# A change to a kernel

A Trainium2 kernel in Tile for eight cores. Each change is traced through the code before it is run; then its result is given, and at the end why.

## The inputs

From the reference program:

~~~python
D_MODEL = 1024
BATCH = 1
SEQ = 128
DEPTH = 2
DEC_BATCH = 1
DEC_SEQ = 1024
PAST_LEN = 128
GRID_W = 64
N_HEADS = 8
N_KV_HEADS = 2
HEAD_DIM = 64
ATTN_WIDTH = N_HEADS * HEAD_DIM
KV_WIDTH = N_KV_HEADS * HEAD_DIM
POOL_WIDTH = D_MODEL - ATTN_WIDTH
POOL_WINDOWS = (2, 4, 8, 16)
N_POOL_GROUPS = len(POOL_WINDOWS)
POOL_GROUP = POOL_WIDTH // N_POOL_GROUPS
FOURIER_WIDTH = D_MODEL // 4
N_FOURIER_GROUPS = 4
FOURIER_GROUP = FOURIER_WIDTH // N_FOURIER_GROUPS
CONV_WIDTH = D_MODEL - FOURIER_WIDTH
CONV_K = 3
D_FF = 2816
FFN_CONV_K = 3
ROPE_THETA = 10000.0
Q_BLOCK = 128
LN_EPS = 1e-6
RMS_EPS = 1e-6
N_EVEN = (DEPTH + 1) // 2
N_ODD = DEPTH // 2
N_ATTN_LAYERS = N_EVEN
IN_EVEN = ATTN_WIDTH + 2 * KV_WIDTH + POOL_WIDTH
IN_ODD = 3 * CONV_WIDTH + FOURIER_WIDTH
DEEPNORM_ALPHA = (2 * DEPTH) ** 0.25
DEEPNORM_BETA = (8 * DEPTH) ** -0.25
kernel_name = 'hybrid_diffusion_prefix_trunk_step'
_drawn_inputs = setup_float32
def setup_float32(seed: int = 0) -> dict:
    key = jax.random.key(0)
    ks = iter(jax.random.split(key, 32))
    def nrm(shape, scale):
        return jax.random.normal(next(ks), shape, jnp.float32) * scale
    D = D_MODEL
    return {
        'x_prompt': nrm((BATCH, SEQ, D), 1.0),
        'x_sample': nrm((DEC_BATCH, DEC_SEQ, D), 1.0),
        'cache_k': nrm((DEC_BATCH, N_ATTN_LAYERS, PAST_LEN, N_KV_HEADS, HEAD_DIM), 1.0),
        'cache_v': nrm((DEC_BATCH, N_ATTN_LAYERS, PAST_LEN, N_KV_HEADS, HEAD_DIM), 1.0),
        'c': nrm((DEC_BATCH, D), 1.0),
        'c_ctx': nrm((D,), 1.0),
        'w_ada': nrm((DEPTH, D, 6 * D), D ** -0.5),
        'b_ada': nrm((DEPTH, 6 * D), 0.02),
        'w_in_even': nrm((N_EVEN, D, IN_EVEN), D ** -0.5),
        'q_norm_g': 1.0 + nrm((N_EVEN, HEAD_DIM), 0.02),
        'k_norm_g': 1.0 + nrm((N_EVEN, HEAD_DIM), 0.02),
        'w_pool': nrm((N_EVEN, N_POOL_GROUPS, POOL_GROUP, POOL_GROUP), POOL_GROUP ** -0.5),
        'pool_scale': 1.0 + nrm((N_EVEN, POOL_WIDTH), 0.02),
        'w_in_odd': nrm((N_ODD, D, IN_ODD), D ** -0.5),
        'conv_w': nrm((N_ODD, CONV_K, CONV_WIDTH), CONV_K ** -0.5),
        'conv_b': nrm((N_ODD, CONV_WIDTH), 0.02),
        'w_out': nrm((DEPTH, D, D), D ** -0.5 * DEEPNORM_BETA),
        'w_up': nrm((DEPTH, D, 2 * D_FF), D ** -0.5),
        'ffn_conv_w': nrm((DEPTH, FFN_CONV_K, D_FF), FFN_CONV_K ** -0.5),
        'ffn_conv_b': nrm((DEPTH, D_FF), 0.02),
        'w_down': nrm((DEPTH, D_FF, D), D_FF ** -0.5 * DEEPNORM_BETA),
        'ln_g': 1.0 + nrm((DEPTH, 2, D), 0.02),
        'ln_b': nrm((DEPTH, 2, D), 0.02),
    }
def setup_float32(seed=0):
    import zlib
    import numpy as np
    out = dict(_drawn_inputs(seed))
    spreads = {}
    factors = {'cache_k': 8.0,
     'cache_v': 8.0,
     'q_norm_g': 8.0,
     'pool_scale': 25.532,
     'conv_b': 8.0,
     'ffn_conv_b': 8.0}
    for name, (base, spread) in spreads.items():
        noise = np.random.default_rng([zlib.crc32(name.encode()), seed]).standard_normal(out[name].shape)
        drawn = base * np.exp(spread * noise) if base else spread * noise
        out[name] = __import__('jax').numpy.asarray(drawn.astype(out[name].dtype))
    for name, factor in factors.items():
        out[name] = (out[name] * factor).astype(out[name].dtype)
    return out
def setup_inputs():
    return {k: jnp.asarray(v).astype(jnp.bfloat16) for k, v in setup_float32(0).items()}
~~~

## The kernel

This version passes the check below. Parts that the changes do not touch are left out, as marked.

~~~python
import math
from contextlib import ExitStack
import ml_dtypes
import numpy as np
from concourse import bass, mybir
from concourse.libnrt import (
    PhysicalAddress,
    get_dma_mask_from_physical,
    logical_to_physical_core_id,
)
from concourse.kernels.custom_comms.operand import DstId, remote_transfer
BF = mybir.dt.bfloat16
# ... lines 13 to 15 left out
AX = mybir.AxisListType
ds = bass.ds
NP_BF = ml_dtypes.bfloat16
ALL = [list(range(8))]
ALPHA = 4.0 ** 0.25
NT = 144
# ... lines 22 to 29 left out
def _consts():
    ident = np.eye(128)
# ... lines 32 to 96 left out
def kernel(tc, ins, outs):
    nc = tc.nc
    y_prompt, y_sample, out_k, out_v = outs
    pid = nc.partition_id()
    par = pid % 2
# ... lines 102 to 106 left out
    with es:
        P = es.enter_context(tc.sbuf_pool(name="persist", bufs=1))
        W = es.enter_context(tc.sbuf_pool(name="weights", bufs=1))
        T = es.enter_context(tc.sbuf_pool(name="temps", bufs=2))
# ... lines 111 to 113 left out
        def mm(tag=None):
            if tag is None:
                bank[0] = (bank[0] + 1) % 8
                tag = "mb" if split_banks[0] and bank[0] in (1, 4, 7) else "mm"
            return PS.tile([128, 512], F32, name=tag, tag=tag, bufs=5 if tag == "mm" else 3)
# ... lines 119 to 124 left out
        def warm(n, dep):
            w = mm()
            in_order([dep] + [nc.tensor.matmul(w[:], ident, ck[:, 0:512], start=True, stop=True) for _ in range(n)])
        loads = []
        def load(out, in_, eng=None, pace=True):
            i = (eng or nc.sync).dma_start(out=out, in_=in_)
            if pace:
                if len(loads) >= 3:
                    tc.add_manual_dep(
                        i.ins, loads[-3].ins.name,
                        mybir.DependencyInfo(mybir.DependencyClass.Sync, mybir.DependencyReason.DATA),
                        reason="pace weight loads",
                    )
                loads.append(i)
            return i
        V, A, G, E = nc.vector, nc.scalar, nc.gpsimd, nc.tensor
# ... lines 141 to 146 left out
        ident, perm = ck[:, 0:128], ck[:, 128:256]
# ... lines 148 to 155 left out
        win0 = W.tile([128, 8, 1280], BF, name="win0", tag="B")
# ... lines 157 to 180 left out
        cTv = cT[:].rearrange("p (c k) -> p k c", c=2)
        ada = P.tile([128, 96, 2], F32, name="ada")
        def ada_mine(nm, w, nblk):
            p = mm()
            pv = p[:, 0:2 * nblk].rearrange("p (b c) -> p b c", c=2)
            for j in range(nblk):
                for k in range(8):
                    E.matmul(pv[:, j, :], w[:, k, j * 128:j * 128 + 128], cTv[:, k, :], start=(k == 0), stop=(k == 7))
            mine = P.tile([128, 2 * nblk], F32, name=f"ada_m{nm}")
            return mine, V.tensor_copy(mine[:], p[:, 0:2 * nblk])
        def gather(ev, mine):
            with tc.collective(replica_groups=ALL, shared_outs=[ev[:]], sems=1) as c:
                (rs,) = c.sems
                inc = c.remote_dma_broadcast_einops(ev[:], mine[:], remote_sem=rs, repeat="R p f -> S p R f")
                c.wait_inc(rs, inc, acquire=[ev[:]])
# ... lines 196 to 198 left out
        def after(i, dep):
            tc.add_manual_dep(
                i.ins, dep.ins.name,
                mybir.DependencyInfo(mybir.DependencyClass.Sync, mybir.DependencyReason.DATA), reason="behind the exchange")
            return i
# ... lines 204 to 208 left out
        bn_t = tab[:, 256:1408].rearrange("p (t g n) -> p t g n", t=2, g=4)
# ... lines 210 to 221 left out
        def load_out(l, tag, dep=None):
# ... lines 223 to 225 left out
            if dep is not None:
                after(i, dep)
            if l == 0:
                for half in range(2):
                    load(w[half * 64:half * 64 + 64, 0:4, :], d[half * 256:half * 256 + 256, :].rearrange("(j p) c -> p j c", p=64))
            else:
# ... lines 232 to 238 stand in the diff
                pr = [None, None]
# ... lines 240 to 254 stand in the diff
        front = ExitStack()
        front.enter_context(tc.manual_schedule(engines={mybir.EngineType.PE, mybir.EngineType.DVE}))
        xh1 = P.tile([128, 1024], BF, name="xh1", tag="xh1")
        xh2 = P.tile([48, 1024], BF, name="xh2", tag="mT")
        prm = P.tile([128, 3, 128], F32, name="prm")
# ... lines 260 to 298 left out
        b_ada_t = P.tile([128, 96], F32, name="b_ada_t")
        V.tensor_copy(b_ada_t[:], pt[:, 0:96])
        ln_apply(xh2, x2, 48, 1)
        u0 = P.tile([128, 8, 176], BF, name="u0", tag="u")
# ... lines 303 to 319 left out
        def mod_v(k):
            V.tensor_scalar(u0[:, k, 0:128], pa[:, k, :], mod(0, 1, k, 0), mod(0, 0, k, 0), op0=ALU.mult, op1=ALU.add)
        for k in (0, 1, 3, 4, 6):
            A.activation(u0[:, k, 0:128], pa[:, k, :], ACT.Identity, scale=mod(0, 1, k, 0), bias=mod(0, 0, k, 0))
        small_mod(0, 32, 1)
        for k in (2, 5, 7):
            mod_v(k)
# ... lines 327 to 341 stand in the diff
                n = self.n
                sq = T.tile([128, 288], BF, name="rsq", tag="rsq")
                A.activation(sq[:, 0:n], p[:, 0:n], ACT.Square)
                ms = mm()
                E.matmul(ms[:, 0:n], blkones, sq[:, 0:n], start=True, stop=True)
# ... lines 347 to 353 stand in the diff
                kn = T.tile([128, 288], BF, name="rkn", tag="rkn")
                V.scalar_tensor_tensor(kn[:, 0:n], self.p[:, 0:n], self.g, rst[:, 0:n], op0=ALU.mult, op1=ALU.mult)
                self.kn = kn
                return kn
            def rope(self):
                nb = self.nb
                knv = self.kn[:, 0:nb * NT].rearrange("p (b n) -> p b n", n=NT)[:, :, 0:128]
                pr = mm()
                prv = pr[:, 0:nb * 128].rearrange("p (b n) -> p b n", n=128)
                E.matmul(prv, perm, knv, start=True, stop=True)
                t1 = T.tile([128, 2, 128], BF, name="rt1", tag="rt1")
                t2 = T.tile([128, 2, 128], BF, name="rt2", tag="rt2", bufs=1)
                cb = cos_t.unsqueeze(1).broadcast_to([128, nb, 128])
                sb = sin_t.unsqueeze(1).broadcast_to([128, nb, 128])
# ... lines 368 to 380 stand in the diff
            for k in range(8):
                c0 = 768 + g * 128
                E.matmul(pp[:, 0:176], win0[:, k, c0:c0 + 128], u0[:, k, :], start=(k == 0), stop=(k == 7))
            return pp
        qg = [P.tile([128, 4, 128], BF, name=f"qg{g}") for g in range(2)]
# ... lines 386 to 389 left out
        def q_finish(b2, rq, t1, t2):
            for hh in range(2):
                sl = slice(hh * 64, hh * 64 + 64)
                qv = qg[b2][0:64].rearrange("p (b e) n -> p b e n", e=2)[:, :, hh, :]
                i = V.tensor_tensor(qv[:, :, 0:128], t1[sl, :, :], t2[sl, :, :], op=ALU.add)
                qpv = qp[b2][0:64].rearrange("p (b e n) -> p b e n", e=2, n=16)[:, :, hh, :]
                V.tensor_copy(qpv, rq.kn[sl, 0:288].rearrange("p (b n) -> p b n", n=NT)[:, :, 128:144])
            return i
        pk = mm()
        for k in (0, 1, 2, 3, 4, 5, 6, 7):
            E.matmul(pk[:, 0:NT], win0[:, k, 512:640], u0[:, k, 0:NT], start=(k == 0), stop=(k == 7))
# ... lines 401 to 420 stand in the diff
        rq0.norm()
# ... lines 422 to 428 stand in the diff
        r1_ = rq1.rope()
        q_finish(1, rq1, *r1_)
        pp3 = pool_proj(3)
        A.activation(pT[:, 2, :], pp2[:, 0:176], ACT.Copy)
        A.activation(pT[:, 3, :], pp3[:, 0:176], ACT.Copy)
        after(load(wada2[:, :, 0:256], ins["w_ada"][0, :, ds(pid * 512 + 2048, 256)].rearrange("(k p) c -> p k c", p=128)), kv_i)
        load(wada2[:, :, 256:512], ins["w_ada"][0, :, ds(pid * 512 + 2304, 256)].rearrange("(k p) c -> p k c", p=128))
        for kh in range(3):
# ... lines 437 to 446 left out
        vaug = P.tile([128, 10, 2, 128], BF, name="vaug", tag="e2")
        G.memset(vaug[:, :, 0, 64:128], 1.0)
        G.memset(vaug[:, :, 1, 0:64], 1.0)
        ctxk = P.tile([128, 2, 128], BF, name="ctxk")
# ... lines 451 to 456 left out
        kp = P.tile([128, 2, 128], BF, name="kp")
        vpT = P.tile([128, 128], BF, name="vpT")
# ... lines 459 to 464 left out
        def s_ctx(g):
            pcx = mm("mb")
            for j in range(4):
                E.matmul(pcx[:, j * 128:j * 128 + 128], qg[g][0:128, j, 0:128], ctxk[0:128, g, :], start=True, stop=True)
# ... lines 469 to 475 stand in the diff
            E.matmul(pp[0:64, 0:128], qp[g][0:128, :], kp[0:128, g, :], start=True, stop=True)
            V.tensor_reduce(mxp[:, g:g + 1], pp[0:64, 0:128], axis=AX.X, op=ALU.max)
        def max_cols(g):
            gs = slice(g * 4, g * 4 + 4)
            V.tensor_reduce(mxs[:, gs], mx3[:, gs, :], axis=AX.X, op=ALU.max)
            V.tensor_scalar(mng[:, gs], mxs[:, gs], -1.0, None, op0=ALU.mult)
# ... lines 482 to 488 left out
        def max_row_prompt(g):
            V.tensor_scalar(mnp[:, g:g + 1], mxp[:, g:g + 1], -1.0, None, op0=ALU.mult)
            pm2 = mm()
            E.matmul(pm2[0:1, 0:64], mnp[:, g:g + 1], ident[0:64, 0:64], start=True, stop=True)
            V.tensor_copy(qp[g][64:65, :], pm2[0:1, 0:64])
# ... lines 494 to 499 stand in the diff
        def pool_out(g):
            po = mm()
            E.matmul(po[:, 0:NT], za[:, g, :], bn_t[:, 0, g, :], start=True, stop=False)
            E.matmul(po[:, 0:NT], zb[:, g, :], bn_t[0:48, 1, g, :], start=False, stop=True)
            A.activation(mT[:, 4 + g, :], po[:, 0:NT], ACT.Copy, scale=pscale[:, g:g + 1])
        pza = mm()
        for g in range(4):
            E.matmul(pza[:, g * 128:g * 128 + 128], pT[:, g, 0:128], wpool[:, g, :], start=True, stop=True)
# ... lines 508 to 532 stand in the diff
        E.transpose(pc[:, 128:256], vpT[:], ident)
        A.activation(okv[:].rearrange("p a n -> p (a n)"), pc[:, 0:256], ACT.Copy)
        for g in range(2):
# ... lines 536 to 542 stand in the diff
            return pt
        def pv_tile(po, g, kt, pt):
            E.matmul(po[:], vaug[:, kt, g, :], pt[:], start=(kt == 0), stop=(kt == 8))
        def normalise(g, po):
            o0, s0 = (0, 64) if g == 0 else (64, 0)
            rc = T.tile([128, 512], F32, name="rc", tag="rc", bufs=1)
            for h in range(2):
                hs = slice(h * 256, h * 256 + 256)
                A.activation(rc[o0:o0 + 64, hs], po[s0:s0 + 64, hs], ACT.Ln)
                A.activation(rc[o0:o0 + 64, hs], rc[o0:o0 + 64, hs], ACT.Exp, scale=-1.0)
                V.tensor_tensor(
                    mT[o0:o0 + 64, h * 2:h * 2 + 2, 0:128], po[o0:o0 + 64, hs].rearrange("p (j n) -> p j n", j=2),
                    rc[o0:o0 + 64, hs].rearrange("p (j n) -> p j n", j=2), op=ALU.mult)
        def prompt_attention(g):
# ... lines 557 to 561 left out
            po = mm()
            E.matmul(po[:, 0:64], vaug[:, 9, g, :], pt[:], start=True, stop=True)
            rc = T.tile([128, 64], F32, name="rc2", tag="rc2", bufs=1)
# ... lines 565 to 569 left out
        po = mm()
        last = None
        for kt in range(4):
            pt = st_tile(0, kt)
            s_chunk(1, *chunks.pop(0))
# ... lines 575 to 598 stand in the diff
        G.tensor_copy(ident_f[:], ident)
        lg = prm[:, 2, 0:32].rearrange("p (i k) -> p i k", k=8)
        lb = prm[:, 2, 32:64].rearrange("p (i k) -> p i k", k=8)
# ... lines 602 to 609 left out
            G.tensor_scalar(lnc[:, :, :, j], kcs[:, src], f / 1024, None, op0=ALU.mult)
        for j in (0, 4):
# ... lines 612 to 618 stand in the diff
            if kt == 5:
                max_cols(1)
            if kt == 6:
# ... lines 622 to 630 stand in the diff
            pt = st_tile(1, kt)
# ... lines 632 to 650 stand in the diff
        G.tensor_tensor(lnk[:, 5, :], ksum[:, 3, :], ksum[:, 3, :], op=ALU.mult)
        G.tensor_tensor(lnk[:, 5, :], ksum[:, 4, :], lnk[:, 5, :], op=ALU.subtract)
        G.tensor_scalar(lnk[:, 5, :], lnk[:, 5, :], 0.0, 1e-6, op0=ALU.max, op1=ALU.add)
        lna = P.tile([128, 2, 4, 8], F32, name="lna")
        G.tensor_scalar(lna[:], prm[:, 2, 0:64].rearrange("p (a i k) -> p a i k", a=2, k=8), ALPHA, None, op0=ALU.mult)
# ... lines 656 to 662 stand in the diff
            G.tensor_tensor(Fc[:, li, :, :, 1], scv, lb[:, li, :].unsqueeze(2).broadcast_to([128, 8, 2]), op=ALU.mult)
# ... lines 664 to 674 stand in the diff
        coefr = P.tile([96, 144], BF, name="coefr")
        front.close()
# ... lines 677 to 680 left out
        def send(c, sem, plan):
            for arm in tc.SwitchCoreId([mybir.EngineType.Pool], n=128):
# ... lines 683 to 685 left out
                for d, s, t, n, ph in sorted(items, key=lambda it: bin(get_dma_mask_from_physical(arm.pa.phys, it[4])).count("1")):
# ... lines 687 to 689 left out
                    tr.append(remote_transfer(dst_ids=[DstId(rid=pa.rid, pnc=pa.pnc)], dma_engine_mask=m, remote_sem=sem.sem, src=s, dst=t))
                c.remote_dma_fused(tr)
        split_banks[0] = True
        last_stat = [None]
# ... lines 694 to 709 left out
        vv = lambda: T.tile([128, 2], F32, name="lnv", tag="lnv", bufs=24)
        def rstd(v, bias, power, out=None):
            l_ = vv()
            nc.scalar.activation(l_[:], v, ACT.Ln, bias=bias)
            r_ = vv() if out is None else out
            nc.scalar.activation(r_[:], l_[:], ACT.Exp, scale=power)
            return r_
# ... lines 717 to 726 stand in the diff
            stt, tt = nc.vector.scalar_tensor_tensor, nc.vector.tensor_tensor
            v1 = vv()
            stt(v1[:], m, -1.0, m, op0=ALU.mult, op1=ALU.mult)
            tt(v1[:], v1[:], S1, op=ALU.add)
# ... lines 731 to 749 left out
            R = vv()
# ... lines 751 to 780 left out
        def residual(li, y, r1, mr1, alx):
# ... lines 782 to 786 left out
            for h in range(2):
                hs = slice(h * 4, h * 4 + 4)
# ... lines 789 to 798 left out
        def out_proj(l, mT, alx, li):
# ... lines 800 to 812 left out
            for m in range(8):
                if m not in ps:
                    ps[m] = mm()
                    part(m, 0, n1)
# ... lines 817 to 822 stand in the diff
            nc.vector.tensor_copy(eg[:, :, 1:2], uo[:, :, ds(par * 15 + 128, 1)])
            upeer = P.tile([128, 8, NT], BF, name=f"upeer{l}", tag="upeer")
# ... lines 825 to 830 left out
            with tc.collective(replica_groups=ALL, shared_outs=[upeer[:], ueL[:], ueR[:]], sems=1, alternate_barrier_sems=True) as c:
                (rs,) = c.sems
                send(c, rs, plan)
                c.wait_inc(rs, 16, acquire=[upeer[:], ueL[:], ueR[:]])
# ... lines 835 to 838 left out
            def gmm(p, b, s):
                ci, off = b // 4, (b % 4) * 128
# ... lines 841 to 845 left out
                gmm(early[b], b, 0)
            nc.vector.tensor_copy(U[:, :, 1, 1:129], upeer[:, :, 0:128])
# ... lines 848 to 853 stand in the diff
                e1 = T.tile([128, 8, 4], BF, name="e1", tag="e1")
                nc.vector.tensor_scalar(e1[:, :, 0:2], ueL[:], mL[:, 6 + s:7 + s], None, op0=ALU.mult)
                nc.vector.scalar_tensor_tensor(U[:, :, s, 0:131:130], oth[:, :, 127:144:16], last, e1[:, :, 0:2], op0=ALU.mult, op1=ALU.add)
                nc.vector.tensor_scalar(e1[:, :, 2:4], ueR[:], mL[:, 8 + s:9 + s], None, op0=ALU.mult)
                nc.vector.scalar_tensor_tensor(U[:, :, s, 129:148:18], oth[:, :, 0:129:128], first, e1[:, :, 2:4], op0=ALU.mult, op1=ALU.add)
            h = P.tile([128, 11, 2, NT], BF, name="h", tag="e1")
            for b in range(11):
                ci, off = b // 4, (b % 4) * 128
# ... lines 862 to 875 left out
                nc.vector.scalar_tensor_tensor(t0[:, 1:295], pa[:, 2:296], wv(2), t0[:, 1:295], op0=ALU.mult, op1=ALU.add)
                sl = T.tile([128, 2, 148], BF, name="fsl", tag="fsl")
                nc.scalar.activation(sl[:].rearrange("p s n -> p (s n)")[:, 1:295], t0[:, 1:295], ACT.Silu)
                pgv = pg[:, 0:288].rearrange("p (s n) -> p s n", s=2)
                nc.vector.tensor_tensor(h[:, b, :, 0:128], sl[:, :, 1:129], pgv[:, :, 0:128], op=ALU.mult)
# ... lines 881 to 887 stand in the diff
            ps = P.tile([128, 8, NT], BF, name=f"psend{l}", tag="mT")
            pr_ = P.tile([128, 8, NT], BF, name=f"precv{l}", tag="upeer")
# ... lines 890 to 896 left out
            with tc.collective(replica_groups=ALL, shared_outs=[pr_[:]], sems=1, alternate_barrier_sems=True) as c:
                (rs,) = c.sems
                send(c, rs, lambda r: [(r ^ 1, ps[:], pr_[:], 16)])
                c.wait_inc(rs, 16, acquire=[pr_[:]])
            if l == 1:
                return finish(h, pr_, alx)
            y, sq, ygs = act_tile("y", "y"), act_tile("sq", "lsq"), act_tile("ygs", "ygs")
            st = stats_begin()
# ... lines 905 to 911 stand in the diff
                down(held[m], m, 0, False)
                for q in cl:
                    close(q)
            return y, ygs, st
        y, ygs, st = out_proj(0, mT, alx, 0)
# ... lines 917 to 926 left out
        def late_loads(dep):
            for wt, o, c0, n in W1:
                for q0 in range(0, n, 256):
                    i = load(wt[:, :, o + q0:o + q0 + 256], win1_d[:, :, c0 + q0:c0 + q0 + 256])
                    if dep is not None:
                        after(i, dep)
                        dep = None
            load(tabb[:], tb_d[ds(pid, 1)].rearrange("o p (k c) -> p (o k) c", k=8))
            load_out(1, "out")
        tabb = W.tile([128, 8, 256], BF, name="tabb", tag="wada1")
        y, ygs, st = ffn(0, u, alx, y, r1, mr1, lambda y, ygs: pair_scale(1, y, ygs))
# ... lines 938 to 945 stand in the diff
        mine2 = P.tile([128, 312], BF, name="f_mine")
        pf = mm()
# ... lines 948 to 952 left out
        nc.scalar.activation(mine2[:, 0:288], pf[:, 0:288], ACT.Copy)
        for i in range(6):
            ph, pc = mm(), mm()
            for k in range(8):
# ... lines 957 to 963 stand in the diff
        e2 = mine2[:, 288:312].rearrange("p (i e) -> p i e", e=4)
        nc.vector.tensor_copy(e2[:, :, 0:2], hcx[:, :, 1:132:130])
        nc.vector.tensor_copy(e2[:, :, 2:4], hcx[:, :, 128:147:18])
        ev2 = P.tile([128, 8, 312], BF, name="f_all", tag="e2")
        with tc.collective(replica_groups=ALL, shared_outs=[ev2[:]], sems=1) as c:
            (rs_,) = c.sems
            inc = c.remote_dma_broadcast_einops(ev2[:], mine2[:], remote_sem=rs_, repeat="R p f -> S p R f")
            c.wait_inc(rs_, inc, acquire=[ev2[:]])
# ... lines 972 to 978 left out
        for i in range(6):
# ... lines 980 to 982 left out
            nc.scalar.activation(bg[:, i, :], pb[:, 0:NT], ACT.Copy)
        edL = ev2[:, ds((pid + 7) % 8, 1), 288:312].rearrange("p o (i e) -> p (o i) e", e=4)
# ... lines 985 to 991 stand in the diff
            V.tensor_tensor(dst, dst, ee[:, e], op=ALU.add)
        mT = P.tile([128, 8, NT], BF, name="mT1", tag="mT")
        for i in range(0, 6, 3):
            V.tensor_tensor(mT[:, i:i + 3, 0:128], cv[:, i:i + 3, 1:129], bg[:, i:i + 3, 0:128], op=ALU.mult)
            V.tensor_tensor(mT[:, i:i + 3, 128:144], cv[:, i:i + 3, 131:147], bg[:, i:i + 3, 128:144], op=ALU.mult)
# ... lines 997 to 1007 left out
        for b in range(2):
            At = T.tile([128, 288], BF, name="fA", tag="fA")
            nc.scalar.activation(At[:], pAs[b][:, 0:288], ACT.Copy)
            po = mm()
# ... lines 1012 to 1023 left out
        ya = [ob[h][:, 0:8, :] for h in range(2)]
        yp = [ob[0][:, 8 + h, :] for h in range(2)]
# ... lines 1026 to 1030 left out
        def finish(h, pr_, alx):
            y, sq, yg = act_tile("y", "y"), act_tile("sq", "lsq"), act_tile("ygs", "ygs")
            with tc.collective(replica_groups=ALL, shared_outs=[ya[0], ya[1], yp[0], yp[1]], sems=3, alternate_barrier_sems=True) as c:
                for q, (t0, t1) in enumerate(GROUPS):
# ... lines 1035 to 1037 left out
                    po = [mm(), mm()]
                    prev = [None]
                    held = {}
# ... lines 1041 to 1044 left out
                    def close(m):
# ... lines 1046 to 1051 left out
                        chain(E.matmul(stp[0:n, 0:1], y[:, m, t0:t1], lnc[:, 3, m, 0:1], start=(m == 0), stop=False))
                        chain(E.matmul(stp[0:n, 4:5], sq[:, m, t0:t1], lnc[:, 3, m, 0:1], start=False, stop=(m == 7)))
                        i = E.matmul(po[m // 4][0:n, (m % 4) * 128:(m % 4) * 128 + 128], yg[:, m, t0:t1], ident, start=(m % 4 == 0), stop=False)
                        chain(i)
                    def down(m):
# ... lines 1057 to 1063 stand in the diff
                            close(m - lag)
                    for m in range(8 - lag, 8):
                        close(m)
                    st = T.tile([128, 5], F32, name="sst1", tag="sst")
# ... lines 1068 to 1074 left out
                    A.activation(cf[0:n, 1:2], l_[0:n, 0:1], ACT.Exp, scale=0.5)
                    A.activation(r_[0:n, 0:1], l_[0:n, 0:1], ACT.Exp, scale=-0.5)
                    pc = mm()
                    E.matmul(pc[0:2, 0:n], cf[0:n, :], ident[0:n, 0:n], start=True, stop=True)
                    cfr = T.tile([2, 128], BF, name="cfr", tag="cfr")
# ... lines 1080 to 1086 stand in the diff
                    plans = [[(0, 0), (0, 1)]] if q == 0 else [[(1, 0)], [(1, 1)]]
                    for items in plans:
                        sem = c.sems[0 if q == 0 else 1 + items[0][1]]
                        for arm in tc.SwitchCoreId([mybir.EngineType.Pool], n=128):
# ... lines 1091 to 1096 left out
                            for q_, hf in items:
# ... lines 1098 to 1100 left out
                                for src, dst, ne in parts:
                                    e = pick(mask, ne)
                                    mask &= ~e
                                    tr.append(remote_transfer(dst_ids=to, dma_engine_mask=e, remote_sem=sem.sem, src=src, dst=dst))
                            c.remote_dma_fused(tr)
                            if r == 0:
                                acq = [t for q_, hf in items for t in ([ya[hf][64 * q_:64 * q_ + 64]] + ([yp[hf]] if q_ else []))]
                                c.wait_inc(sem, 64, acquire=acq)
# ... lines 1109 to 1117 stand in the diff
~~~

## The check

Each version is built for the chip and then run in the instruction-level simulator with its race detector on. The run must end, and the outputs must be finite and agree with the reference within bounds. A version can fail by a data race, a semaphore race, a deadlock, NaN or inf, wrong values, a read of memory that it has not written, or a refusal by the build. The simulator fills memory that was never written with NaN and refuses most reads of bytes that still belong to an earlier tile. Tile gives a tile its slot at its first write; tiles of one tag take their slots in the order in which the code first writes them, while other ready work may be reordered; a deadlock over slots is found when the kernel is built.

## Change 1, to the kernel above

~~~diff
--- before.py
+++ after.py
@@ -232,7 +232,7 @@
                 load(w[:, 0:4, :], d[0:512, :].rearrange("(k p) c -> p k c", p=128))
             wout[l] = w
         CH = ((0, 512), (512, 512), (1024, 384))
-        def load_up(l):
+        def load_up(l, dep=None):
             d = ins["w_up"][l].rearrange("(k p) c -> p k c", p=128)
             ws = []
             for ci, (c0, n) in enumerate(CH):
@@ -240,15 +240,21 @@
                 for s in (1, 0):
                     w = W.tile([128, 8, n], BF, name=f"wup{l}_{ci}_{s}", tag=f"up{ci}{s}")
                     for kh in range(2):
-                        load(w[:, kh * 4:kh * 4 + 4, :], d[:, kh * 4:kh * 4 + 4, ds(par * 1408 + (s * 2816 + c0), n)])
+                        i = load(w[:, kh * 4:kh * 4 + 4, :], d[:, kh * 4:kh * 4 + 4, ds(par * 1408 + (s * 2816 + c0), n)])
+                        if dep is not None:
+                            after(i, dep)
+                            dep = None
                     pr[s] = w
                 ws.append(pr)
             wup[l] = ws
-        def load_dn(l, tag):
+        def load_dn(l, tag, dep=None):
             w = W.tile([128, 11, 1024], BF, name=f"wdn{l}", tag=tag)
             d = ins["w_down"][l].rearrange("(k p) c -> p k c", p=128)
             for k0, k1 in ((0, 2), (2, 4), (4, 6), (6, 8), (8, 10), (10, 11)):
-                load(w[:, k0:k1, :], d[:, k0:k1, :])
+                i = load(w[:, k0:k1, :], d[:, k0:k1, :])
+                if dep is not None:
+                    after(i, dep)
+                    dep = None
             wdn[l] = w
         wada2 = W.tile([128, 8, 1280], BF, name="wada2", tag="A")
         win1_d = ins["w_in_odd"][0].rearrange("(k p) c -> p k c", p=128)
@@ -327,15 +333,20 @@
         pt = param_rows(0, 128)
         V.tensor_copy(prm[:, 0, 96:128], pt[:, 96:128])
         pscale = prm[:, 0, 96:100]
-        convw = prm[:, 0, 100:118]
-        convb = prm[:, 0, 118:124]
+        convw = prm[:, 2, 100:118]
+        convb = prm[:, 2, 118:124]
         kg = prm[:, 0, 125:126]
         qg8 = P.tile([128, 1], F32, name="qg8")
         V.tensor_scalar(qg8[:], prm[:, 0, 124:125], 0.125, None, op0=ALU.mult)
         small_mod(32, 48, 0)
-        mine = P.tile([128, 432], BF, name="kv_mine")
-        G.memset(mine[64:128, 0:288], 0.0)
-        G.memset(mine[64:65, 0:288], 1.0)
+        KP = 80
+        minek = P.tile([KP, 288], BF, name="k_mine")
+        minev = P.tile([128, 144], BF, name="v_mine")
+        evk = P.tile([128, 8, 288], BF, name="k_all", tag="e1")
+        evv = P.tile([128, 8, 144], BF, name="v_all", tag="evv")
+        G.memset(minek[64:KP, :], 0.0)
+        G.memset(minek[64:65, :], 1.0)
+        G.memset(evk[64:128], 0.0)
         class Rms:
             def __init__(self, p, nb, g):
                 self.p, self.nb, self.n, self.g = p, nb, nb * NT, g
@@ -347,7 +358,7 @@
                 self.ms = ms
             def norm(self):
                 n = self.n
-                lnv = T.tile([128, 288], F32, name="rln", tag="rln", bufs=1)
+                lnv = T.tile([128, 288], F32, name="rln", tag="rc", bufs=1)
                 A.activation(lnv[:, 0:n], self.ms[:, 0:n], ACT.Ln, bias=eps[:])
                 rst = T.tile([128, 288], F32, name="rst", tag="rst", bufs=1)
                 A.activation(rst[:, 0:n], lnv[:, 0:n], ACT.Exp, scale=-0.5)
@@ -368,13 +379,10 @@
                 V.tensor_tensor(t1[:, 0:nb, :], knv, cb, op=ALU.mult)
                 V.tensor_tensor(t2[:, 0:nb, :], prv, sb, op=ALU.mult)
                 return t1, t2
-        def q_proj(b2):
-            pq = mm()
-            for b in range(2):
-                for k in range(8):
-                    c0 = (b2 * 2 + b) * 128
-                    E.matmul(pq[:, b * NT:b * NT + NT], win0[:, k, c0:c0 + 128], u0[:, k, 0:NT], start=(k == 0), stop=(k == 7))
-            return pq
+        def q_half(pq, b2, b):
+            for k in range(8):
+                c0 = (b2 * 2 + b) * 128
+                E.matmul(pq[:, b * NT:b * NT + NT], win0[:, k, c0:c0 + 128], u0[:, k, 0:NT], start=(k == 0), stop=(k == 7))
         pT = P.tile([128, 4, 176], BF, name="pT", tag="pT")
         def pool_proj(g):
             pp = mm("mb")
@@ -401,20 +409,28 @@
         pv = mm()
         for k in range(8):
             E.matmul(pv[:, 0:128], u0[:, k, 0:128], win0[:, k, 640:768], start=(k == 0), stop=(k == 7))
+        rk = Rms(pk, 1, kg)
         for k in range(8):
             E.matmul(pv[:, 128:144], win0[:, k, 640:768], u0[:, k, 128:144], start=(k == 0), stop=(k == 7))
-        rk = Rms(pk, 1, kg)
-        V.tensor_copy(mine[:, 288:432], pv[:, 0:144])
-        pq0 = q_proj(0)
         kn = rk.norm()
+        V.tensor_copy(minev[:], pv[:, 0:144])
+        pq0 = mm()
+        q_half(pq0, 0, 0)
         t1, t2 = rk.rope()
+        q_half(pq0, 0, 1)
         for g in range(2):
             sl = slice(g * 64, g * 64 + 64)
-            V.tensor_tensor(mine[0:64, g * 144:g * 144 + 128], t1[sl, 0, :], t2[sl, 0, :], op=ALU.add)
-            V.tensor_copy(mine[0:64, g * 144 + 128:g * 144 + 144], kn[sl, 128:144])
-        ev = P.tile([128, 8, 432], BF, name="kv_all", tag="e1")
-        gather(ev, mine)
-        pq1 = q_proj(1)
+            V.tensor_tensor(minek[0:64, g * 144:g * 144 + 128], t1[sl, 0, :], t2[sl, 0, :], op=ALU.add)
+            kv_i = V.tensor_copy(minek[0:64, g * 144 + 128:g * 144 + 144], kn[sl, 128:144])
+        with tc.collective(replica_groups=ALL, shared_outs=[evk[0:KP], evv[:]], sems=2) as c:
+            ka, va = c.sems
+            ik = c.remote_dma_broadcast_einops(evk[0:KP], minek[:], remote_sem=ka, repeat="R p f -> S p R f")
+            iv = c.remote_dma_broadcast_einops(evv[:], minev[:], remote_sem=va, repeat="R p f -> S p R f")
+            c.wait_inc(ka, ik, acquire=[evk[0:KP]])
+            c.wait_inc(va, iv, acquire=[evv[:]])
+        pq1 = mm()
+        q_half(pq1, 1, 0)
+        q_half(pq1, 1, 1)
         rq0 = Rms(pq0, 2, qg8[:])
         pp0 = pool_proj(0)
         rq1 = Rms(pq1, 2, qg8[:])
@@ -422,7 +438,7 @@
         pp1 = pool_proj(1)
         r0 = rq0.rope()
         rq1.norm()
-        kv_i = q_finish(0, rq0, *r0)
+        q_finish(0, rq0, *r0)
         A.activation(pT[:, 0, :], pp0[:, 0:176], ACT.Copy)
         A.activation(pT[:, 1, :], pp1[:, 0:176], ACT.Copy)
         pp2 = pool_proj(2)
@@ -469,7 +485,7 @@
             V.tensor_reduce(mx3[:, g * 4:g * 4 + 4, 2], pcx[:].rearrange("p (j n) -> p j n", j=4), axis=AX.X, op=ALU.max)
         def s_chunk(g, j, hf):
             s_ = mm("mb")
-            E.matmul(s_[:], qg[g][0:128, j, 0:128], ev[0:128, hf * 4:hf * 4 + 4, g * 144:g * 144 + 128], start=True, stop=True)
+            E.matmul(s_[:], qg[g][0:128, j, 0:128], evk[:, hf * 4:hf * 4 + 4, g * 144:g * 144 + 128], start=True, stop=True)
             V.tensor_reduce(mx3[:, g * 4 + j, hf:hf + 1], s_[:], axis=AX.X, op=ALU.max)
         def s_prompt(g):
             pp = mm()
@@ -494,6 +510,24 @@
         mT = P.tile([128, 8, NT], BF, name="mT0", tag="mT")
         za = P.tile([128, 4, 128], BF, name="za", tag="za")
         zb = P.tile([48, 4, 128], BF, name="zb", tag="xh1")
+        am2 = P.tile([128, 8], F32, name="ada_m2")
+        def ada_mm(nblk, off):
+            p = mm()
+            pv_ = p[:, 0:2 * nblk].rearrange("p (b c) -> p b c", c=2)
+            for j in range(nblk):
+                for k in range(8):
+                    E.matmul(pv_[:, j, :], wada2[:, k, off + j * 128:off + j * 128 + 128], cTv[:, k, :], start=(k == 0), stop=(k == 7))
+            return p
+        def ada2a():
+            return ada_mm(4, 0)
+        def evac_z():
+            A.activation(za[:], pza[:].rearrange("p (g n) -> p g n", g=4), ACT.Copy)
+            A.activation(zb[:], pzb[0:48, :].rearrange("p (g n) -> p g n", g=4), ACT.Copy)
+        def pool_out(g):
+            po = mm()
+            E.matmul(po[:, 0:NT], za[:, g, :], bn_t[:, 0, g, :], start=True, stop=False)
+            E.matmul(po[:, 0:NT], zb[:, g, :], bn_t[0:48, 1, g, :], start=False, stop=True)
+            A.activation(mT[:, 4 + g, :], po[:, 0:NT], ACT.Copy, scale=pscale[:, g:g + 1])
         def evac_z():
             A.activation(za[:], pza[:].rearrange("p (g n) -> p g n", g=4), ACT.Copy)
             A.activation(zb[:], pzb[0:48, :].rearrange("p (g n) -> p g n", g=4), ACT.Copy)
@@ -508,25 +542,27 @@
         pzb = mm()
         for g in range(4):
             E.matmul(pzb[0:48, g * 128:g * 128 + 128], pT[:, g, 128:176], wpool[:, g, :], start=True, stop=True)
+        chunks = [(j, hf) for j in range(4) for hf in range(2)]
+        s_ctx(0)
+        s_chunk(0, *chunks[0])
+        s_chunk(0, *chunks[1])
         evac_z()
-        s_ctx(0)
+        for i in range(2, 8):
+            s_chunk(0, *chunks[i])
+            if i >= 5:
+                pool_out(i - 5)
+        max_cols(0)
         s_ctx(1)
-        chunks = [(j, hf) for j in range(4) for hf in range(2)]
-        for i, (j, hf) in enumerate(chunks):
-            s_chunk(0, j, hf)
-            if i in (2, 3, 4, 5):
-                pool_out(i - 2)
-        max_cols(0)
         s_chunk(1, *chunks[0])
+        pam2 = ada2a()
         pm = max_rows(0)
-        s_chunk(1, *chunks[1])
         put_rows(0, pm)
-        chunks = chunks[2:]
+        chunks = chunks[1:]
         for g in range(2):
-            G.tensor_copy(vaug[:, 0:8, g, g * 64:g * 64 + 64], ev[:, :, 288 + g * 64:288 + g * 64 + 64])
+            G.tensor_copy(vaug[:, 0:8, g, g * 64:g * 64 + 64], evv[:, :, g * 64:g * 64 + 64])
         for g in range(2):
-            G.tensor_copy(kp[:, g, :].rearrange("p (r n) -> p r n", n=16), ev[:, :, g * 144 + 128:g * 144 + 144])
-        G.tensor_copy(vpT[:].rearrange("p (r n) -> p r n", n=16), ev[:, :, 416:432])
+            G.tensor_copy(kp[:, g, :].rearrange("p (r n) -> p r n", n=16), evk[:, :, g * 144 + 128:g * 144 + 144])
+        G.tensor_copy(vpT[:].rearrange("p (r n) -> p r n", n=16), evv[:, :, 128:144])
         pc = PS.tile([128, 512], BF, name="pc", tag="mm")
         for g in range(2):
             E.transpose(pc[:, g * 64:g * 64 + 64], kp[0:64, g, :], ident[0:64, 0:64])
@@ -536,7 +572,7 @@
             G.tensor_copy(vaug[:, 9, g, g * 64:g * 64 + 64], okv[:, 1, g * 64:g * 64 + 64])
         def st_tile(g, kt):
             st = mm()
-            lh = ev[:, kt, g * 144:g * 144 + 128] if kt < 8 else ctxk[:, g, :]
+            lh = evk[:, kt, g * 144:g * 144 + 128] if kt < 8 else ctxk[:, g, :]
             E.matmul(st[:], lh, qg[g][:, :, 0:128], start=True, stop=True)
             pt = T.tile([128, 512], BF, name="pexp", tag="pexp", bufs=3)
             A.activation(pt[:], st[:], ACT.Exp)
@@ -575,24 +611,18 @@
             if last is not None:
                 pv_tile(po, 0, kt - 1, last)
             last = pt
-        am2, am2_i = ada_mine("2", wada2, 10)
-        g2v = P.tile([128, 8, 20], F32, name="ada_g2")
+        V.tensor_copy(am2[:], pam2[:, 0:8])
+        g2v = P.tile([128, 8, 8], F32, name="ada_g2")
         gather(g2v, am2)
+        pool_out(3)
         pt = param_rows(2, 128)
         V.tensor_copy(prm[:, 2, :], pt[:, 0:128])
         pt = param_rows(1, 88)
         V.tensor_copy(prm[:, 1, 0:88], pt[:, 0:88])
-        g2r = g2v[:].rearrange("p r (b c) -> p r b c", c=2)
         G.tensor_tensor(
-            ada[:, 16:48, :].rearrange("p (r b) c -> p r b c", r=8), g2r[:, :, 0:4, :],
-            b_ada_t[:, 16:48].rearrange("p (r b) -> p r b", r=8).unsqueeze(3).broadcast_to([128, 8, 4, 2]), op=ALU.add)
-        G.tensor_tensor(
-            ada[:, 48:96, :].rearrange("p (r b) c -> p r b c", r=8), g2r[:, :, 4:10, :],
-            b_ada_t[:, 48:96].rearrange("p (r b) -> p r b", r=8).unsqueeze(3).broadcast_to([128, 8, 6, 2]), op=ALU.add)
-        for o in (32, 56, 80):
-            G.tensor_scalar(ada[:, o:o + 8, :], ada[:, o:o + 8, :], 1.0, None, op0=ALU.add)
-        convw = prm[:, 2, 100:118]
-        convb = prm[:, 2, 118:124]
+            ada[:, 16:48, :], g2v[:].rearrange("p r (b c) -> p (r b) c", c=2),
+            b_ada_t[:, 16:48].unsqueeze(2).broadcast_to([128, 32, 2]), op=ALU.add)
+        G.tensor_scalar(ada[:, 32:40, :], ada[:, 32:40, :], 1.0, None, op0=ALU.add)
         mL = P.tile([128, 10], F32, name="mL")
         G.tensor_copy(mL[:], tab[:, 1440:1450])
         ident_f = P.tile([128, 128], F32, name="ident_f")
@@ -612,7 +642,7 @@
             G.memset(lnc[:, :, :, j], 1 / 1024)
         for kt in range(4, 9):
             pt = st_tile(0, kt)
-            if chunks:
+            for _ in range(min(len(chunks), 2 if kt == 4 else 1)):
                 s_chunk(1, *chunks.pop(0))
             pv_tile(po, 0, kt - 1, last)
             last = pt
@@ -622,9 +652,7 @@
                 pm = max_rows(1)
                 put_rows(1, pm)
         pv_tile(po, 0, 8, last)
-        for g in range(2):
-            s_prompt(g)
-            max_row_prompt(g)
+        rc0 = T.tile([128, 512], F32, name="rc0", tag="rc", bufs=1)
         po1 = mm()
         last = None
         for kt in range(9):
@@ -632,19 +660,28 @@
             if last is not None:
                 pv_tile(po1, 1, kt - 1, last)
             last = pt
-            if kt == 1:
-                normalise(0, po)
+            if kt == 0:
+                s_prompt(0)
+                s_prompt(1)
+                V.reciprocal(rc0[0:64, 0:256], po[64:128, 0:256])
             if kt == 2:
+                max_row_prompt(0)
+                max_row_prompt(1)
+                V.reciprocal(rc0[0:64, 256:512], po[64:128, 256:512])
+                V.tensor_tensor(
+                    mT[0:64, 0:4, 0:128], po[0:64, :].rearrange("p (j n) -> p j n", j=4),
+                    rc0[0:64, :].rearrange("p (j n) -> p j n", j=4), op=ALU.mult)
+            if kt == 3:
                 pk = mm()
                 E.matmul(pk[:, 0:160], ones_d, kcs[:].rearrange("p j i k -> p (j i k)"), start=True, stop=True)
-            if kt == 3:
+                ksum = P.tile([128, 5, 4], F32, name="ksum")
+                V.tensor_reduce(ksum[:], pk[:, 0:160].rearrange("p (j i k) -> p j i k", j=5, i=4), axis=AX.X, op=ALU.add)
+            if kt == 5:
                 prompt_attention(0)
-            if kt == 5:
+            if kt == 6:
                 prompt_attention(1)
         pv_tile(po1, 1, 8, last)
         normalise(1, po1)
-        ksum = P.tile([128, 5, 4], F32, name="ksum")
-        V.tensor_reduce(ksum[:], pk[:, 0:160].rearrange("p (j i k) -> p j i k", j=5, i=4), axis=AX.X, op=ALU.add)
         lnk = P.tile([128, 6, 4], F32, name="lnk")
         for j, src, f in ((0, 0, -1.0), (1, 1, 1.0), (2, 2, -2.0), (3, 3, -2.0), (4, 3, 1.0)):
             G.tensor_scalar(lnk[:, j, :], ksum[:, src, :], f, None, op0=ALU.mult)
@@ -656,7 +693,8 @@
         Fc = P.tile([128, 3, 8, 2, 4], F32, name="Fc")
         FR = P.tile([96, 8, 128], BF, name="FR")
         Fb = P.tile([128, 3, 8, 8], BF, name="Fb")
-        for li, (l, sc_, sh_) in enumerate(((0, 4, 3), (1, 1, 0), (1, 4, 3))):
+        def fields(li):
+            l, sc_, sh_ = ((0, 4, 3), (1, 1, 0), (1, 4, 3))[li]
             scv = ada[:, l * 48 + sc_ * 8:l * 48 + sc_ * 8 + 8, :]
             shv = ada[:, l * 48 + sh_ * 8:l * 48 + sh_ * 8 + 8, :]
             G.tensor_tensor(Fc[:, li, :, :, 0], scv, lg[:, li, :].unsqueeze(2).broadcast_to([128, 8, 2]), op=ALU.mult)
@@ -664,11 +702,13 @@
             G.tensor_copy(Fc[:, li, :, :, 2], scv)
             G.tensor_copy(Fc[:, li, :, :, 3], shv)
             G.tensor_copy(Fb[:, li].rearrange("p k c -> p (k c)"), Fc[:, li].rearrange("p k c j -> p (k c j)"))
+        fields(0)
         def field_rows(li):
             pt = PS.tile([128, 8, 128], BF, name="ptf", tag="mm")
             for k in range(8):
                 E.transpose(pt[0:8, k, :], Fb[:, li, k, :], ident)
             V.tensor_copy(FR[32 * li:32 * li + 8], pt[0:8])
+        field_rows(0)
         coef = P.tile([128, 24], BF, name="coef")
         G.memset(coef[:], 0.0)
         G.memset(coef[:].rearrange("p (s q) -> p s q", q=12)[:, :, 3], 1.0)
@@ -717,10 +757,25 @@
         def bcast(p, v):
             nc.tensor.matmul(p[:, 0:128], v[:, 0:1].broadcast_to([128, 128]), ident_f[:], start=True, stop=True)
             nc.tensor.matmul(p[:, 128:144], v[:, 1:2].broadcast_to([128, 128]), ident_f[:, 112:128], start=True, stop=True)
+        am3 = P.tile([128, 12], F32, name="ada_m3")
+        g3v = P.tile([128, 8, 12], F32, name="ada_g3")
+        def gap(li):
+            if li == 0:
+                p = ada_mm(6, 512)
+                V.tensor_copy(am3[:], p[:, 0:12])
+        def ada3():
+            gather(g3v, am3)
+            G.tensor_tensor(
+                ada[:, 48:96, :], g3v[:].rearrange("p r (b c) -> p (r b) c", c=2),
+                b_ada_t[:, 48:96].unsqueeze(2).broadcast_to([128, 48, 2]), op=ALU.add)
+            for o in (56, 80):
+                G.tensor_scalar(ada[:, o:o + 8, :], ada[:, o:o + 8, :], 1.0, None, op0=ALU.add)
+            fields(1)
+            fields(2)
         def pair_ln(li, st_ps, ygs, uo):
             kc = lambda j: lnk[:, j, li:li + 1]
-            field_rows(li)
-            warm(6, last_stat[0])
+            gap(li)
+            warm(8 if li else 4, last_stat[0])
             st = T.tile([128, 2, 6], F32, name="sst", tag="sst")
             nc.vector.tensor_copy(st[:], st_ps)
             m, S4, S2, S5, S1, S3 = (st[:, :, c] for c in range(6))
@@ -817,6 +872,8 @@
                 part(m, n1, 8)
                 evac(ps[m], m, y, sq, ygs, st, li, l, 2, alx, sc)
             return y, ygs, st
+        got_u = [None]
+        got_p = [None]
         def ffn(l, uo, alx, y1, r1, mr1, finish):
             eg = T.tile([128, 8, 2], BF, name="eg", tag="eg")
             nc.vector.tensor_copy(eg[:, :, 0:1], uo[:, :, ds(par * 127, 1)])
@@ -848,6 +905,7 @@
             got = nc.vector.tensor_copy(U[:, :, 1, 131:147], upeer[:, :, 128:144])
             if l == 0:
                 late_loads(got)
+            got_u[0] = got
             for s, own, oth in ((0, uo, upeer), (1, upeer, uo)):
                 first = mL[:, 4 + s:5 + s]
                 last = mL[:, 5 - s:6 - s]
@@ -881,7 +939,11 @@
                 nc.vector.tensor_tensor(h[:, b, :, 128:144], sl[:, :, 131:147], pgv[:, :, 128:144], op=ALU.mult)
                 if b == 3:
                     residual(2 * l, y1, r1, mr1, alx)
+                if b == 1 and l == 0:
+                    ada3()
                 if b == 6 and l == 0:
+                    field_rows(1)
+                    field_rows(2)
                     A.dma_start(out=out_k[0, 0].rearrange("t g d -> t (g d)"), in_=okv[:, 0, :])
                     A.dma_start(out=out_v[0, 0].rearrange("t g d -> t (g d)"), in_=okv[:, 1, :])
             nc.scalar.preload_act_table_set("natural_log_exp_and_others")
@@ -905,7 +967,9 @@
             sc = finish(y, ygs)
             held = {}
             def close(m):
-                nc.tensor.matmul(held[m][:, 0:NT], ident, pr_[:, m, :], start=False, stop=True)
+                i = nc.tensor.matmul(held[m][:, 0:NT], ident, pr_[:, m, :], start=False, stop=True)
+                if got_p[0] is None:
+                    got_p[0] = i
                 evac(held.pop(m), m, y, sq, ygs, st, 2 * l + 1, l, 5, alx, sc)
             for m, cl in ((0, ()), (1, ()), (2, (0,)), (3, (1, 2)), (4, (3,)), (5, (4, 5)), (6, (6,)), (7, (7,))):
                 held[m] = mm()
@@ -938,8 +1002,7 @@
         u = P.tile([128, 8, NT], BF, name="u", tag="u")
         r1, mr1 = pair_ln(1, st, ygs, u)
         alx = P.tile([128, 8, NT], BF, name="alx", tag="alx")
-        load_up(1)
-        load_dn(1, "dn")
+        load_up(1, got_p[0])
         hcx = P.tile([128, 6, 148], BF, name="hcx", tag="pT")
         V.memset(hcx[:, :, 0:131:130], 0.0)
         V.memset(hcx[:, :, 129:148:18], 0.0)
@@ -957,7 +1020,7 @@
                 nc.tensor.matmul(ph[:, 0:NT], w1k(i * 128, k), u[:, k, :], start=(k == 0), stop=(k == 7))
             for k in range(8):
                 nc.tensor.matmul(pc[:, 0:NT], w1k(1536 + i * 128, k), u[:, k, :], start=(k == 0), stop=(k == 7))
-            hs = T.tile([128, NT], F32, name="hs", tag="hs")
+            hs = T.tile([128, NT], F32, name="hs", tag="rsq")
             nc.scalar.activation(hs[:], ph[:, 0:NT], ACT.Copy)
             nc.vector.tensor_tensor(hcx[:, i, 1:129], pc[:, 0:128], hs[:, 0:128], op=ALU.mult)
             nc.vector.tensor_tensor(hcx[:, i, 131:147], pc[:, 128:144], hs[:, 128:144], op=ALU.mult)
@@ -985,7 +1048,8 @@
         edR = ev2[:, ds((pid + 1) % 8, 1), 288:312].rearrange("p o (i e) -> p (o i) e", e=4)
         fpT = P.tile([128, 2, 128], BF, name="fpT")
         for b in range(2):
-            V.tensor_copy(fpT[:, b, :].rearrange("p (r n) -> p r n", n=16), ev2[:, :, 256 + b * 16:272 + b * 16])
+            got_f = V.tensor_copy(fpT[:, b, :].rearrange("p (r n) -> p r n", n=16), ev2[:, :, 256 + b * 16:272 + b * 16])
+        load_dn(1, "dn", got_f)
         ee = P.tile([128, 2, 6, 2], F32, name="ee")
         for e, (ed, c0, mk, cj, dst) in enumerate(((edL, 2, 2, 0, cv[:, :, 1:132:130]), (edR, 0, 3, 2, cv[:, :, 128:147:18]))):
             V.scalar_tensor_tensor(ee[:, e], ed[:, :, c0:c0 + 2], mL[:, mk:mk + 1], convw[:, cj * 6:cj * 6 + 6].unsqueeze(2).broadcast_to([128, 6, 2]), op0=ALU.mult, op1=ALU.mult)
@@ -1057,7 +1121,7 @@
                         held[m] = mm()
                         for k in range(11):
                             E.matmul(held[m][:, 0:n], wdn[1][:, k, m * 128:m * 128 + 128], h[:, k, 0, t0:t1], start=(k == 0), stop=False)
-                    lag = 2 if q == 0 else 1
+                    lag = 4 if q == 0 else 1
                     for m in range(8):
                         down(m)
                         if m >= lag:
@@ -1080,7 +1144,7 @@
                     V.tensor_copy(cfr[:, 0:n], pc[0:2, 0:n])
                     for hf in range(2):
                         E.matmul(po[hf][0:n, :], cfr[:, 0:n], gb_rows[:, hf * 512:hf * 512 + 512], start=False, stop=True)
-                        if hf == 0 or q == 0:
+                        if hf == 0:
                             A.activation(xo[q][hf], po[hf][0:n, :], ACT.Copy, scale=r_[0:n, 0:1])
                         else:
                             V.tensor_scalar(xo[q][hf], po[hf][0:n, :], r_[0:n, 0:1], None, op0=ALU.mult)
@@ -1109,9 +1173,10 @@
             return None
         ffn(1, u, alx, y, r1, mr1, finish)
         ysv = y_sample[0].rearrange("(r q p) c -> q p r c", q=2, p=64)
-        for q in range(2):
-            for hf in range(2):
-                hs = slice(hf * 512, hf * 512 + 512)
-                (nc.sync if hf == 0 else nc.scalar).dma_start(out=ysv[q][:, :, hs], in_=ya[hf][64 * q:64 * q + 64])
-                if q == 1:
-                    (nc.sync if hf == 0 else nc.scalar).dma_start(out=y_prompt[0][:, hs], in_=yp[hf])
+        with tc.If(pid == 0):
+            for q in range(2):
+                for hf in range(2):
+                    hs = slice(hf * 512, hf * 512 + 512)
+                    nc.sync.dma_start(out=ysv[q][:, :, hs], in_=ya[hf][64 * q:64 * q + 64])
+                    if q == 1:
+                        nc.sync.dma_start(out=y_prompt[0][:, hs], in_=yp[hf])
~~~

### Trace

1. Hunks in order.
 - `load_up`/`load_dn` gain `dep`.
 - `convw`/`convb` become views of `prm[:, 2]`.
 - `mine` splits into `minek` [80,288] and `minev` [128,144]. `ev` splits into `evk` (tag "e1") and `evv` (new tag), with `G.memset(evk[64:128])`.
 - `rln` moves to tag "rc". `q_proj` splits into halves. The gather becomes a collective with `sems=2`, and `kv_i` moves earlier.
 - The second modulation gather splits: `am2` (4 blocks) in the front, `am3` (6 blocks) in `gap`/`ada3`.
 - Score chunks are reordered, and `normalise(0, po)` becomes reciprocals into `rc0`.
 - `fields`/`field_rows` split; `got_p` and `got_f` are new; `hs` moves to tag "rsq".
 - Final `lag` goes from 2 to 4, an evacuation moves engine, and the output DMAs go under `tc.If(pid == 0)`.

2. Is every row of `evk` written before it is read? `s_chunk` and `st_tile` read all 128 partitions. Rows 0-79 arrive by the broadcast of `minek[:]`, and `G.memset(evk[64:128], 0.0)` covers 80-127. In `minek`, rows 0-63 get the rope sums in columns 0-127 and `kn` in columns 128-143 for each g. Row 64 is one and rows 65-79 are zero, as in the old `mine`. The memset and remote writes overlap on rows 64-79. `shared_outs=[evk[0:KP], evv[:]]` names those bytes, so the memset precedes the exchange in the tracked order, and each wait carries its own `acquire`. Closed.

3. Two broadcasts, two semaphores: `ka` counts only `ik`, `va` only `iv`. Neither can fill the other's count. `evv` columns 0-127 are V and 128-143 its prompt transpose, matching old columns 288-415 and 416-431. `vaug`, `vpT` and `kp` read those offsets.

4. `pv` takes two accumulation groups with the `rk` square-sum matmul between them. The first group's stop comes before the second's start, and `ms` is another bank. The second start clears bits, not data, as the Trainium skill's PSUM page states, so columns 0-127 survive. The two halves of `pq0`, split around `rope`, are the same case.

5. Can the front's PSUM slots cycle, given that PE and DVE keep program order there? All unnamed tiles use "mm", 5 slots. At the K stage: `pk`, `pv`, `ms`, `pq0`, then the rope tile. `kn` has freed `pk` and `ms` by then. With `pq1`: `pq0`, `pq1`, two `ms`, one rope tile, at most 5. `pam2` lives across `pm`, `pc`, `po` and the `st` tiles of kt 0-3; the transient ones are drained by ScalarE or an earlier DVE copy. At the second head group, kt 0: `po`, `po1`, `st`, two prompt score tiles make 5. The first `st` is freed by its exp. `po` is released at kt 2 by the multiply. No cycle.

6. Chunk counts: 8 for g=1, one issued early, 7 left. kt 0-3 pop 4, kt 4 pops 2, kt 5 pops 1, then `max_cols(1)` at kt 5. For g=0 all eight precede `max_cols(0)`. `pool_out` runs for 0,1,2 at i=5,6,7 and for 3 after the gather; all four follow `evac_z()`.

7. `rc0` shares the one "rc" slot with `rln` and `rc`. The last `rln` is read in `rq1.norm()`. `rc0` is written at kt 0 and 2 and consumed at kt 2; `normalise(1, po1)` writes its `rc` after. Reciprocal of `po[64:128]` matches `s0 = 64` for g=0, and its multiply has one PSUM input. `hs` is 144*4 = 576 bytes, the same as `rsq` at 288*2.

8. Modulation: `am2` covers blocks r*4+b into `ada[:, 16:48]`, so g2v (8*4)*2 fits. Layer-0 fields need 32-39 and 24-31; the plus one is on 32-39. `am3` gives r*6+b into 48-95, with plus one on 56 and 80, exactly what `fields(1)` (56, 48) and `fields(2)` (80, 72) read.
 `ada3` runs at b 1 of layer 0, `field_rows(1)` and `(2)` at b 6, before the `pair_scale(1, ...)` call that follows that loop. `gap(0)` reads `wada2[:, :, 512:1280]` in layer 0's `pair_ln`. The lines placing the next tag "A" tile are left out.

9. Do the six groups of `ada_mm(6, 512)`, outside the manual schedule, disturb each other? They share one tile and bank. Same-engine accesses keep queue order there, so each group stops before the next start.

10. The added gather sits between two exchanges with `alternate_barrier_sems=True`. Every core runs the same collective order, and the printed file already mixes both kinds. Its data semaphore belongs to its own block. The printed lines show no second wait on it.

11. Load dependencies: `got_p[0]` is set by the first `close` of layer 0, before `load_up(1, got_p[0])`. `got_f` follows the `ev2` wait, and that exchange needs no `wdn[1]` bytes. Pacing chains run backward in code, so no loop forms. `wdn[1]` is written before `ffn(1)` reads it.

12. Does `lag = 4` exhaust banks? `po` has two tiles, the second first written only in `close(4)`, `stp` presumably one, held tiles five: 8 tiles in all, not all held at once. Eight consecutive counter values give exactly 5 "mm" and 3 "mb". For the sixth held tile, the tag may differ from the one `close(0)` freed. Outside the manual schedule of PE and DVE, `close(1)` depends on its own held tile, `pr_` and the chain of earlier closes, beside operands made before these closes. The printed `down` matmuls are not in that chain, so later closes can run and free either tag. No cycle is shown.

13. Space: `evv` adds 2304 bytes; "e1" falls from 6912 to 6336, the separate `rln` (1152) and two `hs` (1152) go. Net about 570 saved, and `g2v`/`g3v` roughly match the old size.

14. The output guard: the final `c.wait_inc(sem, 64, acquire=acq)` stands under `if r == 0`, so core 0 is the one that waits for the gathered rows. `tc.If(pid == 0)` makes the reader that same core. The destination list `to` is left out. Moving all DMAs to `nc.sync` changes no data.

15. Weighing: no certain fault was met. The riskiest new access is the full-height read of `evk`, closed by `G.memset(evk[64:128], 0.0)` with the `evk[0:KP]` acquire. What remains is the unseen output convention and the tighter bank use at `lag = 4`. The forecast is that the version passes.

Verdict before the run: it passes the check (chance of passing: 77 in 100).

### Result

The version passed the check.

## Why change 1 passed

A near version read memory that it had not written, or went out of bounds:

~~~text
concourse.bass_interp.WorkerFailure: Worker process crashed during simulation: 1 (exit code 1), 2 (exit code 1), 3 (exit code 1), 4 (exit code 1), 5 (exit code 1), 6 (exit code 1), 7 (exit code 1), 8 (exit code 1)
Worker 1 raised RuntimeError: Attempt to read data for sbuf tensor mx3_519 (id: 77) accessed memory that's partially uninitialized
(The other workers' errors are in this exception's `raised`, and on stderr.)
~~~

From that version to this one:

~~~diff
--- before.py
+++ after.py
@@ -334,6 +334,6 @@
         V.tensor_copy(prm[:, 0, 96:128], pt[:, 96:128])
         pscale = prm[:, 0, 96:100]
-        convw = prm[:, 0, 100:118]
-        convb = prm[:, 0, 118:124]
+        convw = prm[:, 2, 100:118]
+        convb = prm[:, 2, 118:124]
         kg = prm[:, 0, 125:126]
         qg8 = P.tile([128, 1], F32, name="qg8")
@@ -643,5 +643,5 @@
         for kt in range(4, 9):
             pt = st_tile(0, kt)
-            if chunks:
+            for _ in range(min(len(chunks), 2 if kt == 4 else 1)):
                 s_chunk(1, *chunks.pop(0))
             pv_tile(po, 0, kt - 1, last)
~~~

The place most easily broken is the count of group-1 score chunks. The change keeps seven for the `st_tile(0, kt)` loops (`chunks = chunks[1:]`), where the earlier kernel kept six (`chunks[2:]`). `max_cols(1)` still runs at `kt == 5` and reduces all of `mx3[:, 4:8, :]`.

Each `s_chunk(1, j, hf)` writes one column, `mx3[:, 4 + j, hf]`. kt 0 to 3 pop four chunks, which leaves three. With `if chunks:` kt 4 and kt 5 pop one each, and (3, 1) is not popped until kt 6. `max_cols(1)` therefore reads `mx3[:, 7, 1]` before any write. The near version's message says that a read of `mx3` met partially uninitialized memory, and the loop line is what leaves that column unwritten. The message names the tensor but not the column, so the column comes from the count.

`for _ in range(min(len(chunks), 2 if kt == 4 else 1))` pops two at kt 4 and one at kt 5. All seven are then written before the reduction. The earlier kernel was safe with `if chunks:` because six chunks are used up by kt 5: four, one, one.

The deciding rule, that every element a reduction reads must be written first, is the check's own; the count is the code's.

On a chip. No chip run of this version is shown, and a pass in the simulator leaves that open.

The trace in hindsight. The forecast was right. Step 6 decided it: it counted 7 left, 4 + 2 + 1, all before `max_cols(1)`, which is the line the near run shows to matter. Step 15 nevertheless named the `evk` read as the riskiest.

Step 5 is false: "kt 0: `po`, `po1`, `st`, two prompt score tiles make 5". `po1` is first written by `pv_tile` at kt 1, so four slots are held at kt 0.

Step 3's last sentence is false for `kp`: it reads `evk[:, :, g * 144 + 128:g * 144 + 144]`, and only `vaug` and `vpT` read the `evv` offsets.

Step 8's tag "A" tile, step 12's `stp` count ("presumably") and step 14's destination list rested on left-out lines. For this run the pass settles the `lag = 4` bank doubt and the output convention under `tc.If(pid == 0)`.

To carry over. When a change alters how many items are done before a loop that drains a list at a fixed rate, recount the pops up to the trip where a reduction reads every item's result.
